# A change to a kernel

A Trainium2 kernel in Tile. Each change is traced through the code before it is run; then its result is given, and at the end why.

## The inputs

From the reference program:

~~~python
D_MODEL = 1024
BATCH = 1
SEQ = 1024
DEPTH = 2
DEC_BATCH = 1
DEC_SEQ = 32
PAST_LEN = 1024
CHUNK = 64
Q_BLOCK = 128
D_MIX = D_MODEL
A_HEADS = 8
A_HALF = 32
A_VDIM = 2 * A_HALF
B_HEADS = 4
B_DIM = 64
B_LEFT_CHUNKS = 8
B_REL_CLIP = 128
C_HEADS = 4
C_NOPE = 64
C_ROPE = 32
C_VDIM = 64
C_Q_LORA = 256
C_KV_LORA = 128
ROPE_THETA = 10000.0
T5_BUCKETS = 32
T5_MAX_DIST = 128
MEM_LEN = 256
M_HEADS = 4
M_DIM = 64
D_FF = 2816
CONV_W = 3
EPS = 1e-6
NEG = -1e30
N_MIX_PRE, N_MIX_POST, N_X_PRE, N_X_POST, N_F_PRE, N_F_POST, N_MEM = 0, 1, 2, 3, 4, 5, 6
N_NORMS = 7
IN_SIZES = (A_HEADS * 2 * A_HALF, A_HEADS * 2 * A_HALF, A_HEADS * A_VDIM,
            B_HEADS * B_DIM, B_HEADS * B_DIM, B_HEADS * B_DIM,
            C_Q_LORA, C_KV_LORA, C_ROPE)
IN_OFFSETS = tuple(int(v) for v in np.cumsum(IN_SIZES)[:-1])
D_IN = sum(IN_SIZES)
kernel_name = 'hybrid_chunk_stream_encoder_step'
~~~

The reference program's inputs, by name, type and shape:

~~~text
x_prompt: float32 [1, 1024, 1024]
x_sample: float32 [1, 32, 1024]
cache_a_k: float32 [2, 1, 1024, 8, 64]
cache_a_v: float32 [2, 1, 1024, 8, 64]
cache_b_k: float32 [2, 1, 512, 4, 64]
cache_b_v: float32 [2, 1, 512, 4, 64]
cache_c_latent: float32 [2, 1, 1024, 128]
cache_c_rope_k: float32 [2, 1, 1024, 32]
cache_mem_k: float32 [2, 1, 256, 4, 64]
cache_mem_v: float32 [2, 1, 256, 4, 64]
state_ffn_conv: float32 [2, 1, 2, 2816]
mem_prompt: float32 [1, 256, 1024]
w_in: float32 [2, 1024, 2720]
w_out: float32 [2, 1024, 1024]
norms: float32 [2, 7, 1024]
diff_lambda: float32 [2, 4, 32]
diff_subln: float32 [2, 64]
t5_bias: float32 [32, 8]
band_rel_bias: float32 [2, 4, 257]
mla_q_norm: float32 [2, 256]
mla_w_uq: float32 [2, 256, 384]
mla_kv_norm: float32 [2, 128]
mla_w_ukv: float32 [2, 128, 512]
w_xq: float32 [2, 1024, 256]
w_mk: float32 [2, 1024, 256]
w_mv: float32 [2, 1024, 256]
w_xo: float32 [2, 256, 1024]
w_gate: float32 [2, 1024, 2816]
w_up: float32 [2, 1024, 2816]
conv_w: float32 [2, 3, 2816]
conv_b: float32 [2, 2816]
w_down: float32 [2, 2816, 1024]
~~~

## The kernel

This version passes the check below. Parts that the changes do not touch are left out, as marked.

~~~python
import math
from collections import deque
from contextlib import ExitStack
import numpy as np
import concourse.bass as bass
import concourse.tile as tile
from concourse import mybir
F32 = mybir.dt.float32
F32R = mybir.dt.float32r
AF = mybir.ActivationFunctionType
ALU = mybir.AluOpType
AX = mybir.AxisListType
DEPTH, S, SD, T = 2, 1024, 32, 1056
KT = 8
FT = 22
MEM = 256
EPS = 1e-6
BIG = 1e30
CH = [(0, 352), (352, 352), (704, 352)]
W = 352
XC = [(i * 264, 264) for i in range(4)]
XW = 264
NQ = S // 128
C_NORM, C_SUB, C_QN, C_KVN, C_CONV, C_STATE = 0, 112, 114, 118, 120, 296
NCST = 384
class Enc:
    pipe = []
    def __init__(self, ctx, tc, io):
        self.tc, self.nc, self.io = tc, tc.nc, io
        self.n = 0
        self.sb = ctx.enter_context(tc.tile_pool(name="sb", bufs=1))
        self.pp = ctx.enter_context(tc.tile_pool(name="pp", bufs=1, space=bass.MemoryType.PSUM))
        self.dr = ctx.enter_context(tc.tile_pool(name="dr", bufs=1, space=bass.MemoryType.DRAM))
    BUFS = dict(X=16, V=4, op=4, vr=1, e0=2, e1=1, s=3, wr=2, wh=3, wl=3, zn=2, ob=2, st=2, qt=3, sm=8,
                strip=2, sst=1, qb=1, sg=1, kn=2, vn=3, sel=3)
    COLS = dict(X=T, V=T, op=T, vr=T + 2, e0=T + 2, e1=T + 2, s=2 * T, wr=1024, wh=1024, wl=1024, zn=3 * W, ob=512, st=XW,
                qt=2 * XW, sm=8, strip=256, sst=160, qb=256, sg=256, kn=128, vn=256, sel=128)
    def t(self, tag, dt=F32):
        self.n += 1
        return self.sb.tile([128, self.COLS[tag]], dt, tag=tag, bufs=self.BUFS[tag], name=f"{tag}_{self.n}")
    def const(self, shape, name, dt=F32):
        return self.sb.tile(shape, dt, tag=name, bufs=1, name=name)
    side = "tr"
    PB = dict(g=2, sc=2, tr=2)
    def ps(self, tag):
        self.n += 1
        cols = 1024 if tag == "sc" else 512
        return self.pp.tile([128, cols], F32, tag=tag, bufs=self.PB[tag], name=f"ps_{tag}_{self.n}")
    def dram(self, shape, name, dt=F32):
        return self.dr.tile(shape, dt, tag=name, bufs=1, name=name)
    def dma(self, out, in_):
        return self.nc.sync.dma_start(out, in_)
    def dma_r(self, out, in_):
        return self.nc.gpsimd.dma_start(out, in_)
# ... lines 55 to 68 left out
    def lo(self, eng, out, in_, hi, scale=None):
        nc = self.nc
        h = hi.bitcast(F32)
        if scale is not None:
            nc.vector.scalar_tensor_tensor(out, in_, scale, h, op0=ALU.mult, op1=ALU.subtract)
        elif eng == "dve":
            nc.vector.tensor_sub(out, in_, h)
        else:
            nc.gpsimd.tensor_sub(out, in_, h)
    def weights(self, src, n=1024, eng="act", rows=128, dest=None):
        raw = self.t("wr")
        self.dma(raw[:rows, :n], src)
        h, lo = dest or (self.t("wh", F32R), self.t("wl", F32R))
        self.hi(eng, h[:rows, :n], raw[:rows, :n])
        self.lo("pool", lo[:rows, :n], raw[:rows, :n], h[:rows, :n])
        return h, lo
    def mm3(self, out, pairs):
        nc = self.nc
        n = len(pairs)
        for i, (wh, wl, xh, xl) in enumerate(pairs):
            nc.tensor.matmul(out, wh, xh, start=(i == 0), stop=False)
            nc.tensor.matmul(out, wh, xl, start=False, stop=False)
            nc.tensor.matmul(out, wl, xh, start=False, stop=(i == n - 1))
    def ln_exp_set(self):
        nc = self.nc
        return nc.scalar.add_instruction(mybir.InstLoadActFuncSet(name=nc.get_next_instruction_name(), act_func_set_id=6))
    def rstd(self, ps, d, r):
        nc = self.nc
        nc.scalar.activation(r, ps, AF.Ln, bias=self.eps, scale=1.0 / d)
        nc.scalar.activation(r, r, AF.Exp, scale=-0.5)
        return r
# ... lines 100 to 114 left out
    def setup(self):
        nc, io = self.nc, self.io
        self.cst = self.const([128, NCST], "cst")
        self.dma(self.cst, io["cst"])
        self.ones = self.const([128, 128], "ones")
        nc.vector.memset(self.ones, 1.0)
        self.small = self.const([128, 8], "small")
        self.eps = self.small[:, 0:1]
        nc.vector.memset(self.eps, EPS)
# ... lines 124 to 151 left out
        p = self.ps("tr")[:8, :384]
# ... lines 153 to 156 left out
    def strip_b(self, l):
        nc = self.nc
        tb, v = self.t("ob"), self.t("ob")[:4, :384]
        self.dma(tb[:4, :257], self.io["band"][l])
        nc.vector.memset(v, 0.0)
        nc.vector.tensor_scalar(v[:, 127:383], tb[:4, 0:256], tb[:4, 0:1], -1.0, op0=ALU.subtract, op1=ALU.mult)
        self.stripB = self.make_strip(v, 4, f"sB{l}")
    def make_strip(self, v, h, name):
        d = self.dram([h, 384], name + "v")
        self.dma(d[:, :], v)
        b = self.dram([h, 128, 384], name)
        s = d[:, :]
        self.dma(b[:, :, :], bass.AP(tensor=s.tensor, offset=s.offset, ap=[[384, h], [0, 128], [1, 384]]))
        return b
    def strip_ap(self, b, h, rows, n, nh=None):
        s = b[:, :, :]
        ap = [[383, rows], [1, n]]
        if nh:
            ap = [[128 * 384, nh]] + ap
        return bass.AP(tensor=s.tensor, offset=s.offset + h * 128 * 384 + 127, ap=ap)
    def strip(self, b, h):
        s = self.t("strip")
        self.dma(s, self.strip_ap(b, h, 128, 256))
        self.nc.gpsimd.memset(s[0:64, 192:256], BIG)
        return s
    def mem_setup(self):
# ... lines 183 to 190 left out
        for l in range(DEPTH):
# ... lines 192 to 194 left out
            for k in range(KT):
# ... lines 196 to 199 left out
                nc.vector.scalar_tensor_tensor(b, mt[k], g, a.bitcast(F32), op0=ALU.mult, op1=ALU.subtract)
                mn.append((a, b))
            yield
            dk = self.dram([128, 2, MEM], f"mk{l}")
            dv = self.dram([128, 2, MEM], f"mv{l}")
            for which, name in ((0, "w_mk"), (1, "w_mv")):
                for m in range(2):
# ... lines 207 to 217 left out
                        q = self.ps("tr")
# ... lines 219 to 223 left out
                    yield
            self.mk.append(dk)
            self.mv.append(dv)
    def gain(self, l, which, k):
        c = C_NORM + l * 56 + which * 8 + k
        return self.cst[:, c : c + 1]
    def prenorm(self, xs, l, which, xh, xl, lo=("pool",), tag="zn"):
        nc = self.nc
        r = self.inv_rms(xs, self.ones, 1024.0, XW, tag=tag)
        for k in range(KT):
            a = self.t("st")
            nc.vector.scalar_tensor_tensor(a, xs[k], self.gain(l, which, k), r, op0=ALU.mult, op1=ALU.mult)
            self.hi("act", xh[k], a)
            self.lo(lo[k % len(lo)], xl[k], a, xh[k])
    def prenorm_late(self, xs, l, which, xh, xl, r=None):
        nc = self.nc
        for k in range(KT):
            g = self.gain(l, which, k)
            nc.scalar.activation(xh[k], xs[k], AF.Identity, scale=g)
            nc.vector.scalar_tensor_tensor(xl[k], xs[k], g, xh[k].bitcast(F32), op0=ALU.mult, op1=ALU.subtract)
            if k % 4 == 3:
                yield
        return self.inv_rms(xs, self.ones, 1024.0, XW, r=r)
    def new_x(self):
        return [self.t("X", F32R) for _ in range(KT)], [self.t("X", F32R) for _ in range(KT)]
    def chunk_pages(self):
        pages = [self.t("X", F32R) for _ in range(4)]
        aps = [[pages[2 * x + k // 4][:, (k % 4) * XW : (k % 4 + 1) * XW] for k in range(KT)] for x in range(2)]
        return aps[0], aps[1]
    def residual(self, src, cs, tag="qt"):
        out = []
        n = self.COLS[tag] // XW
        for k in range(0, KT, n):
            x = self.t(tag).rearrange("p (k c) -> p k c", k=n)
            self.dma(x, src[k : k + n, :, cs].rearrange("k p c -> p k c"))
            out += [x[:, i] for i in range(n)]
        return out
    def postnorm(self, ys, l, which, xs, out, store=None, tag="zn"):
        nc = self.nc
        r = self.inv_rms(ys, self.ones, 1024.0, XW, tag=tag)
        yield
        for k in range(KT):
            nc.vector.scalar_tensor_tensor(ys[k], ys[k], self.gain(l, which, k), r, op0=ALU.mult, op1=ALU.mult)
            (nc.gpsimd if k % 2 else nc.vector).tensor_add(out[k], ys[k], xs[k])
            if store:
                self.dma(store(k), out[k])
            if k == 3:
                yield
    def z_tile(self, l, mt, evac, cols=128):
        wh, wl = self.weights(self.io["w_in"][l, mt])
        for c0, w in CH:
            cs = slice(c0, c0 + w)
            p = self.ps("g")[:cols, :w]
            self.mm3(p, [(wh[:, k * 128 : k * 128 + cols], wl[:, k * 128 : k * 128 + cols], self.Xh[k][:, cs], self.Xl[k][:, cs])
                         for k in range(KT)])
            evac(p, c0, cs)
            yield
    def store2(self, d, hl, cs):
        self.dma(d[:, :, cs].rearrange("x p c -> p x c").bitcast(F32), hl.bitcast(F32))
    def stack(self, d, hl, order, n, cs):
        for i, x in enumerate(order):
            self.dma(d[:, i, :, cs].bitcast(F32), hl[:, x].bitcast(F32))
    def z_q(self, l, mt, scale, d, n):
        def evac(p, c0, cs):
            z = self.t("zn", F32R).rearrange("p (x c) -> p x c", x=3)
            self.hi("act", z[:, 0], p, scale)
            self.lo("dve", z[:, 1], p, z[:, 0], scale)
            self.stack(d, z, (0, 1, 0) if n == 32 else (0, 1), n, cs)
        yield from self.z_tile(l, mt, evac)
    def out_cols(self, dst, raw, c0, first):
        a = max(first, c0)
        if a < c0 + W:
            self.dma(dst[:, a - first : c0 + W - first], raw[:, a - c0 : W])
    def z_k(self, l, mt, dst, first, d, n):
        nc = self.nc
        def evac(p, c0, cs):
            z = self.t("zn", F32R).rearrange("p (x c) -> p x c", x=3)
            raw = z[:, 2].bitcast(F32)
            nc.scalar.activation(raw, p, AF.Copy)
            self.out_cols(dst, raw, c0, first)
            self.hi("dve", z[:, 0], raw)
            self.lo("pool", z[:, 1], raw, z[:, 0])
            self.stack(d, z, (0, 0, 1), n, cs)
        yield from self.z_tile(l, mt, evac)
    def z_v(self, l, mt, dst, first, vn, pages):
        nc = self.nc
        raw = self.t("vr")[:, :T]
        def evac(p, c0, cs):
            nc.scalar.activation(raw[:, cs], p, AF.Copy)
# ... lines 313 to 318 left out
        for j in range(2):
# ... lines 320 to 326 left out
            self.lo("dve", v[:, :, :, 64:128], q4, v[:, :, :, 0:64])
            pages.append(v)
        yield
    def transposes(self, e, kts, e0):
        out = []
        for g in range(0, len(kts), 4):
            q = self.ps("tr")
            for i, (kt, s) in enumerate(kts[g : g + 4]):
                c = (kt - e0) * 128
                self.nc.tensor.transpose(q[:, i * 128 : i * 128 + 128], e[:, c : c + 128], self.ident)
            out.append(q)
        return out
    def split_banks(self, banks, kts, aT, half):
        for q, g in zip(banks, range(0, len(kts), 4)):
            s0, n = kts[g][1], len(kts[g : g + 4])
            q3 = q[:, : n * 128].rearrange("p (k c) -> p k c", k=n)
            oh, ol = (a[:, s0 : s0 + n, half * 128 : half * 128 + 128] for a in aT)
            self.hi("act", oh, q3)
            self.lo("dve", ol, q3, oh)
    def push(self, stages):
        self.pipe.append([0, stages])
        self.step()
    def step(self):
        todo = []
        for u in self.pipe:
            todo += [(place, f) for age, place, f in u[1] if age == u[0]]
            u[0] += 1
        self.pipe = [u for u in self.pipe if any(age >= u[0] for age, _, _ in u[1])]
        for _, f in sorted(todo, key=lambda x: x[0]):
            f()
    def flush(self):
        while self.pipe:
            self.step()
    def finish_unit(self, t, e, P, box, kts, slots, k0, spans, v, tag, out):
        banks = []
        def turn():
            banks.extend(self.transposes(e(), kts, k0))
        def split():
            if t % 2 == 0:
                box.append(self.aT_tile(slots))
            self.split_banks(banks, kts, box[0], t % 2)
        def product():
            a = self.pv_sum(self.pv(v, box[0], spans, tag), slice(0, 64))
            self.dma(out, a)
        return turn, split, product
    def aT_tile(self, n):
        if n <= 4:
            a = self.t("s", F32R)[:, :2048].rearrange("p (x k c) -> p x k c", x=2, k=4)
            return a[:, 0], a[:, 1]
        return [self.t("s", F32R)[:, :2048].rearrange("p (k c) -> p k c", k=8) for _ in range(2)]
    PORDER = (2, 0, 3, 1)
    def pv(self, v, aT, spans, tag="tr"):
        nc = self.nc
        p = self.ps(tag)[:, :256]
        n = len(spans)
        for i, (kt, s, a, b) in enumerate(spans):
            nc.tensor.matmul(p[:, a:b], v(kt), aT[0][:, s, a:b], start=(i == 0), stop=False)
            nc.tensor.matmul(p[:, a:b], v(kt), aT[1][:, s, a:b], start=False, stop=(i == n - 1))
        return p
    def pv_sum(self, p, rows):
        nc = self.nc
        z = self.t("ob")
        tmp = z[0:64, 0:256]
        a = z[rows, 256:512]
        nc.scalar.activation(tmp, p[64:128, :256], AF.Copy)
        nc.vector.tensor_add(a, p[0:64, :256], tmp)
        return a
    def o_split(self, p, hpos, oh, ol, cs):
        r = slice(64 * hpos, 64 * hpos + 64)
        a = self.pv_sum(p, r)
        self.hi("act", oh[r, cs], a)
        self.lo("pool", ol[r, cs], a, oh[r, cs])
    def softmax_tail(self, sc, n, m, e, z):
        self.nc.scalar.activation(e[:, :n], sc, AF.Exp, bias=m, scale=-1.0, accum_out=z)
    def attn_a(self, l, p, qd, kd, pages, od):
        nc = self.nc
        for h2 in range(2):
            h = 2 * p + h2
            head = {}
            for P in self.PORDER:
                box, tiles = [], {}
                spans = [(k, k, 0, 256) for k in range(2 * P + 1)] + [(2 * P + 1, 2 * P + 1, 128, 256)]
                def load(P=P, tiles=tiles, h=h, h2=h2, head=head):
                    if not head:
                        head["strip"] = self.strip(self.stripA, h)
                        for c in range(2):
                            k = head[c] = self.t("op", F32R)
                            self.dma_r(k[:96, :S], kd[2 * h2 + c, :, :, :S].rearrange("x d c -> (x d) c"))
                    qt = tiles["q"] = self.t("qt", F32R)[:, :512].rearrange("p (c q) -> p c q", c=2)
                    self.dma_r(qt[:96], qd[2 * h2 : 2 * h2 + 2, :, :, P * 256 : P * 256 + 256].rearrange("c x d q -> (x d) c q"))
                for t in (2 * P, 2 * P + 1):
                    n = (t + 1) * 128
                    far = max(0, n - 256)
                    w = {}
                    for cs in ((1, 0),) if n <= 512 else ((1,), (0,)):
                        def scores(n=n, far=far, t=t, cs=cs, w=w, tiles=tiles, head=head):
                            slot = self.ps("sc")
                            if 1 in cs:
                                w["sm"] = self.t("sm")
                            sm = w["sm"]
                            sc = {c: slot[:, i * 512 : i * 512 + n] for i, c in enumerate(cs)}
                            w["sc"] = sc
                            qs = slice((t % 2) * 128, (t % 2) * 128 + 128)
                            for c in cs:
                                for a in range(0, n, 512):
                                    b = min(n, a + 512)
                                    nc.tensor.matmul(sc[c][:, a:b], tiles["q"][:96, c, qs], head[c][:96, a:b], start=True, stop=True)
                            if far and len(cs) == 2:
                                nc.vector.tensor_reduce(sm[:, 4:6], slot.rearrange("p (c n) -> p c n", c=2)[:, :, :far],
                                                        axis=AX.X, op=ALU.min)
                            for i, c in enumerate(cs):
                                m = 4 + i
                                if far and len(cs) == 1:
                                    nc.vector.tensor_reduce(sm[:, m : m + 1], sc[c][:, :far], axis=AX.X, op=ALU.min)
                                nc.vector.tensor_tensor_reduce(
                                    sc[c][:, far:n], sc[c][:, far:n], head["strip"][:, 256 - (n - far) : 256], 1.0,
                                    sm[:, m : m + 1] if far else BIG, ALU.add, ALU.min, sm[:, c : c + 1])
                        def weights(n=n, cs=cs, w=w):
                            sm, sc = w["sm"], w.pop("sc")
                            for c in cs:
                                e = w[c] = self.t("e%d" % c)
                                self.softmax_tail(sc[c], n, sm[:, c : c + 1], e, sm[:, 2 + c : 3 + c])
                                nc.vector.reciprocal(sm[:, 2 + c : 3 + c], sm[:, 2 + c : 3 + c])
                                if c:
                                    nc.gpsimd.tensor_scalar(e[:, :n], e[:, :n], sm[:, 3:4], self.nlam[:, l : l + 1],
                                                            op0=ALU.mult, op1=ALU.mult)
                        def combine(n=n, w=w):
                            nc.vector.scalar_tensor_tensor(w[0][:, :n], w[0][:, :n], w["sm"][:, 2:3], w[1][:, :n],
                                                           op0=ALU.mult, op1=ALU.add)
                        stages = [(2, 5, scores), (3, 1, weights)]
                        if t % 2 == 0 and 1 in cs:
                            stages.append((0, 6, load))
                        if 0 in cs:
                            turn, split, product = self.finish_unit(
                                t, lambda w=w: w[0], P, box, [(k, k) for k in range(t + 1)], 2 * P + 2, 0, spans,
                                lambda kt, h2=h2: pages[kt // 4][:, kt % 4, h2, :], "tr",
                                od[64 * h2 : 64 * h2 + 64, P * 256 : P * 256 + 256])
                            stages += [(4, 2, combine), (5, 0, turn), (5, 3, split)]
                            if t % 2:
                                stages.append((6, 4, product))
                        self.push(stages)
                        yield
    def attn_one(self, t, n, k0, get, qkmm, mask, finish, load):
        nc = self.nc
        w = {}
        def scores():
            sc = w["sc"] = self.ps("sc")[:, :n]
            for a in range(0, n, 512):
                b = min(n, a + 512)
                qkmm(sc[:, a:b], k0 * 128 + a, k0 * 128 + b)
            mask(sc, n)
            sm = w["sm"] = self.t("sm")
            strip = get().get("strip")
            if strip is not None:
                far = max(0, n - 256)
                if far:
                    nc.vector.tensor_reduce(sm[:, 4:5], sc[:, :far], axis=AX.X, op=ALU.min)
                nc.vector.tensor_tensor_reduce(sc[:, far:n], sc[:, far:n], strip[:, 256 - (n - far) : 256], 1.0,
                                               sm[:, 4:5] if far else BIG, ALU.add, ALU.min, sm[:, 0:1])
            else:
                nc.vector.tensor_reduce(sm[:, 0:1], sc, axis=AX.X, op=ALU.min)
        def weights():
            sm = w["sm"]
            self.e_tags.rotate(-1)
            e = w["e"] = self.t(self.e_tags[0])
            self.softmax_tail(w.pop("sc"), n, sm[:, 0:1], e, sm[:, 1:2])
            nc.vector.reciprocal(sm[:, 1:2], sm[:, 1:2])
            nc.gpsimd.tensor_scalar(e[:, :n], e[:, :n], sm[:, 1:2], 1.0, op0=ALU.mult, op1=ALU.mult)
        turn, split, product = finish(lambda: w["e"])
        stages = [(2, 5, scores), (3, 1, weights), (self.TURN, 0, turn), (self.TURN, 3, split)]
        if t % 2 == 0:
            stages.append((0, 6, load))
        else:
            stages.append((self.TURN + 1, 4, product))
        self.push(stages)
    TURN = 5
    def attn_b(self, l, p, qd, kd, pages, od):
        nc = self.nc
        for h2 in range(2):
            h = 2 * p + h2
            head = {}
            for P in self.PORDER:
                base = max(0, 2 * P - 4)
                tiles, box = {}, []
                def load(P=P, tiles=tiles, h=h, h2=h2, head=head):
                    if not head:
                        head["strip"] = self.strip(self.stripB, h)
                        kh, kl = head["k"] = [self.t("op", F32R) for _ in range(2)]
                        self.dma_r(kh[:, :S], kd[h2, 0:2, :, :S].rearrange("x d c -> (x d) c"))
                        self.dma_r(kl[:64, :S], kd[h2, 2, :, :S])
                    q = tiles["q"] = self.t("qt", F32R)
                    self.dma_r(q[:, :256], qd[h2, :, :, P * 256 : P * 256 + 256].rearrange("x d c -> (x d) c"))
                lo2 = max(0, 2 * P - 3)
                spans = [(k, k - base, 0, 256) for k in range(lo2, 2 * P + 1)]
                if lo2 > base:
                    spans.append((base, 0, 0, 128))
                spans.append((2 * P + 1, 2 * P + 1 - base, 128, 256))
                for t in (2 * P, 2 * P + 1):
                    def qkmm(out, a, b, t=t, tiles=tiles, head=head):
                        kh, kl = head["k"]
                        qs = tiles["q"][:, (t % 2) * 128 : (t % 2) * 128 + 128]
                        nc.tensor.matmul(out, qs, kh[:, a:b], start=True, stop=False)
                        nc.tensor.matmul(out, qs[:64], kl[:64, a:b], start=False, stop=True)
                    def mask(sc, n, t=t):
                        if t >= 4:
                            nc.vector.memset(sc[64:128, 0:64], BIG)
                    k0 = max(0, t - 4)
                    def finish(e, t=t, P=P, box=box, k0=k0, base=base, spans=spans, h2=h2):
                        return self.finish_unit(
                            t, e, P, box, [(k, k - base) for k in range(k0, t + 1)], 2 * P + 2 - base, k0, spans,
                            lambda kt: pages[kt // 4][:, kt % 4, h2, :], "tr",
                            od[64 * h2 : 64 * h2 + 64, P * 256 : P * 256 + 256])
                    self.attn_one(t, (t - k0 + 1) * 128, k0, lambda head=head: head, qkmm, mask, finish, load)
                    yield
    def attn_c(self, l, h, qd, kd, pages, od):
        nc = self.nc
        head = {}
        def mask(sc, n):
            nc.vector.memset(sc[0:64, n - 64 : n], BIG)
        for P in self.PORDER:
            tiles, box = {}, []
            def load(P=P, tiles=tiles):
                if not head:
                    k = head["k"] = [self.t("op", F32R) for _ in range(2)]
                    for r in range(2):
                        self.dma_r(k[r][:96, :S], kd[r, h, :, :S])
                q = tiles["q"] = self.t("qt", F32R)[:, :512].rearrange("p (x q) -> p x q", x=2)
                self.dma_r(q[:96], qd[:, h, :, P * 256 : P * 256 + 256].rearrange("x d c -> d x c"))
            spans = [(kt, kt, 0, 256) for kt in range(2 * P + 1)] + [(2 * P + 1, 2 * P + 1, 128, 256)]
            for t in (2 * P, 2 * P + 1):
                def qkmm(out, a, b, t=t, tiles=tiles):
                    q, k = tiles["q"], head["k"]
                    qs = slice((t % 2) * 128, (t % 2) * 128 + 128)
                    nc.tensor.matmul(out, q[:96, 0, qs], k[0][:96, a:b], start=True, stop=False)
                    nc.tensor.matmul(out, q[:96, 0, qs], k[1][:96, a:b], start=False, stop=False)
                    nc.tensor.matmul(out, q[:96, 1, qs], k[0][:96, a:b], start=False, stop=True)
                def finish(e, t=t, P=P, box=box, spans=spans):
                    return self.finish_unit(
                        t, e, P, box, [(k, k) for k in range(t + 1)], 2 * P + 2, 0, spans,
                        lambda kt: pages[kt // 2][:, kt % 2, h, :], "tr",
                        od[64 * (h % 2) : 64 * (h % 2) + 64, P * 256 : P * 256 + 256])
                self.attn_one(t, (t + 1) * 128, 0, lambda: head, qkmm, mask, finish, load)
                yield
    def sample_soft(self, Sg, n, pair=None):
        nc = self.nc
        sm = self.t("sm")
        nc.vector.tensor_reduce(sm[:, 0:1], Sg[:, :n], axis=AX.X, op=ALU.min)
        nc.scalar.activation(Sg[:, :n], Sg[:, :n], AF.Exp, bias=sm[:, 0:1], scale=-1.0, accum_out=sm[:, 1:2])
        nc.vector.reciprocal(sm[:, 1:2], sm[:, 1:2])
        d = self.t("sel")
        if pair is None:
            nc.vector.tensor_scalar(d, self.ident, sm[:, 1:2], None, op0=ALU.mult)
            return d
        nc.vector.tensor_scalar(d[0:64, :64], self.ident[0:64, 0:64], sm[0:64, 1:2], None, op0=ALU.mult)
        nc.vector.tensor_scalar(d[64:128, :64], self.ident[64:128, 64:128], sm[64:128, 1:2], pair[64:128],
                                op0=ALU.mult, op1=ALU.mult)
        return d[:, :64]
    def sample_scores(self, Sg, w, mms, c0, strip, n):
        nc = self.nc
        p = self.ps("g")[:, :w]
        for i, (a, b) in enumerate(mms):
            nc.tensor.matmul(p, a, b, start=(i == 0), stop=(i == len(mms) - 1))
        b0 = n - 160 if strip is not None else n
        cut = min(max(b0 - c0, 0), w)
        if cut > 0:
            nc.scalar.activation(Sg[:, c0 : c0 + cut], p[:, :cut], AF.Copy)
        if cut < w:
            s0 = c0 + cut - b0
            nc.vector.tensor_add(Sg[:, c0 + cut : c0 + w], p[:, cut:w], strip[:, s0 : s0 + w - cut])
    def sample_pt(self, Sg, nk, d, m, base=0, new=True, tag="X"):
        nc = self.nc
        per = 512 // m
        a = self.t(tag)[:, : nk * m]
        for k0 in range(0, nk, per):
            n = min(per, nk - k0)
            q = self.ps(self.side)
# ... lines 603 to 614 left out
    def sample_pv(self, parts, nh):
        nc = self.nc
        p = self.ps(self.side)
        for i, (a, v) in enumerate(parts):
            for h in range(nh):
                hs = slice(h * 32, h * 32 + 32)
                nc.tensor.matmul(p[0:64, hs], v(h), a[:, hs], start=(i + h == 0), stop=(i == len(parts) - 1 and h == nh - 1))
        p4 = p[0:64, : nh * 32].rearrange("p (m h q) -> p m h q", h=2, q=32)
        o = self.t("sel")[:, : nh * 16].rearrange("p (m q) -> p m q", q=32)
        nc.scalar.activation(o[0:64], p4[:, :, 0], AF.Copy)
        nc.vector.tensor_copy(o[64:128], p4[:, :, 1])
        return o
    def raw(self, src, rows=128, n=1024, tag="wl"):
        t = self.t(tag)[:rows, :n]
        self.dma(t, src)
        return t
    def sample_a(self, l, p, qd, kd, vn, od):
        nc, io = self.nc, self.io
        k = self.raw(io["cak"][l, p])
        qb = self.t("qb")[:, :128]
        nc.gpsimd.memset(qb, 0.0)
        sg = self.t("sg")
        for i, (d, x) in enumerate(((qd, 0), (qd, 1), (kd, 0), (kd, 2))):
            self.dma(sg[:, 32 * i : 32 * i + 32], d[:, x, :, S:T].bitcast(F32))
        sst = self.t("sst")
# ... lines 640 to 650 left out
        for c0, w, a in ((0, 512, k[:, 0:512]), (512, 512, k[:, 512:1024]), (1024, 32, kn)):
# ... lines 652 to 658 left out
        parts = [(aT[i], lambda h, i=i: v[:, i * 128 + h * 64 : i * 128 + h * 64 + 64]) for i in range(8)]
        parts.append((aN, lambda h: vn[:, h]))
        o = self.sample_pv(parts, 2)
        self.dma(od[:, S:T], o[:, 0])
        yield
    def qb_heads(self, hi, lo):
        qb = self.t("qb")[:, :256].rearrange("p (m c) -> p m c", m=2)
        self.nc.gpsimd.memset(qb, 0.0)
        for h in range(4):
            r = slice(64 * (h % 2), 64 * (h % 2) + 64)
            self.nc.gpsimd.tensor_add(qb[r, h // 2, 32 * h : 32 * h + 32], hi(h // 2)[r], lo(h // 2)[r])
        return qb
    def sample_b(self, l, qds, kds, vn, ods):
        nc, io = self.nc, self.io
        k = self.raw(io["cbk"][l])
        sg = self.t("sg").rearrange("p (a m x c) -> p a m x c", a=2, m=2, x=2)
# ... lines 675 to 678 left out
        sst = self.t("sst")
        self.dma(sst, self.strip_ap(self.stripB, 0, 32, 160, nh=4))
        yield
        qb = self.qb_heads(lambda m: sg[:, 0, m, 0], lambda m: sg[:, 0, m, 1])
# ... lines 683 to 694 left out
        parts = [(aT[i], lambda h, i=i: v[:, i * 256 + h * 64 : i * 256 + h * 64 + 64]) for i in range(4)]
        parts.append((aN, lambda h: vn[:, h]))
        o = self.sample_pv(parts, 4)
        for m in range(2):
# ... lines 699 to 702 left out
        sg = self.t("sg")[:, :128].rearrange("p (m x c) -> p m x c", m=2, x=2)
# ... lines 704 to 710 left out
        qb = self.qb_heads(lambda m: sg[:, m, 0], lambda m: sg[:, m, 1])
# ... lines 712 to 716 left out
        sg = self.t("sg")[:32].rearrange("p (x h c) -> p x h c", x=2, h=4)
# ... lines 718 to 755 left out
    def z_cq(self, l, cq):
        nc = self.nc
        for m in range(2):
            def evac(p, c0, cs, m=m):
                raw = self.t("zn")[:, :W]
                nc.scalar.activation(raw, p, AF.Copy)
                self.dma(cq[m, :, cs], raw)
            yield from self.z_tile(l, 18 + m, evac)
    def z_ckv(self, l, lat, kcd):
        nc, io = self.nc, self.io
        def evac_kv(p, c0, cs):
            z = self.t("zn")
            w = [z[:, i * W : i * W + W] for i in range(3)]
            raw = w[0]
            nc.scalar.activation(raw, p, AF.Copy)
            r = self.inv_rms([raw], self.ones, 128.0, work=w[1:])
            nc.vector.scalar_tensor_tensor(raw, raw, self.cst[:, C_KVN + l : C_KVN + l + 1], r, op0=ALU.mult, op1=ALU.mult)
            self.dma(io["o_lat"][l, :, cs], raw)
            self.dma(lat[:, cs], raw)
# ... lines 775 to 789 left out
        yield from self.z_tile(l, 21, evac_pe, cols=64)
# ... lines 791 to 811 left out
    def c_queries(self, l, cq, out):
# ... lines 813 to 816 left out
        def load(c0, w):
            cs = slice(c0, c0 + w)
            rt = self.t("X").rearrange("p (x c) -> p x c", x=3)
            self.dma(rt[:, 0:2], io["rope"][:, :, cs].rearrange("x p c -> p x c"))
            xp = self.t("X")[:, :T].rearrange("p (x c) -> p x c", x=3)
            self.dma(xp[:, 0:2], cq[:, :, cs].rearrange("m p c -> p m c"))
            return [xp[:, m] for m in range(2)], rt
        nxt = load(*CH[0])
        yield
        for i, (c0, w) in enumerate(CH):
# ... lines 827 to 839 left out
            for i in (2, 3, 0, 1):
# ... lines 841 to 861 left out
                yield
        out.append(qd)
    def c_values(self, ukv, lat):
        nc = self.nc
        (uh, ul), (lath, latl) = ukv, lat
        pages = []
        for j in range(4):
# ... lines 869 to 875 left out
            self.lo("dve", v[:, :, :, 64:128], p4, v[:, :, :, 0:64])
            pages.append(v)
        return pages
    def proj_chunk(self, ws, xs, c0, w, evac, tags=("g",)):
        cs = slice(c0, c0 + w)
        for m in range(KT):
            ms = slice(m * 128, m * 128 + 128)
            p = self.ps(tags[m % len(tags)])[:, :w]
            self.mm3(p, [(wh[:, ms], wl[:, ms], xh[:, cs], xl[:, cs]) for (wh, wl), (xh, xl) in zip(ws, xs)])
            evac(m, p)
            yield
    def accumulate(self, y, first, cs):
        nc = self.nc
        def evac(m, p):
            if first:
                nc.scalar.activation(y[m][:, cs], p, AF.Copy)
            else:
                nc.vector.tensor_add(y[m][:, cs], y[m][:, cs], p)
        return evac
    def proj_group(self, wsrc, xs, y, first, chunks=CH, tags=("g", "tr")):
        ws = [self.weights(s) for s in wsrc]
        for c0, w in chunks:
            self.emit(self.proj_chunk(ws, xs, c0, w, self.accumulate(y, first, slice(c0, c0 + w)), tags))
    def new_y(self):
        return [self.t("V" if m < 4 else "op") for m in range(KT)]
    @staticmethod
    def seq(*gens):
        for g in gens:
            yield from g
    @staticmethod
    def emit(gen):
        for _ in gen or ():
            pass
    @staticmethod
    def chain(*steps):
        for f, *a in steps:
            yield from f(*a) or ()
            yield
    @staticmethod
    def both(*gens):
        live = list(gens)
        while live:
            for g in list(live):
                try:
                    next(g)
                except StopIteration:
                    live.remove(g)
                else:
                    yield
    @staticmethod
    def merge(main, n, fill, steps, rest=False):
        done = 0
        for i, _ in enumerate(main):
            while done < (i + 1) * steps // n:
                next(fill, None)
                done += 1
        if rest:
            for _ in fill:
                pass
    def mix(self, l):
# ... lines 936 to 941 left out
        def a_qk(p):
            yield from self.z_q(l, 3 * p, sa, zA[p][0], 32)
            yield from self.z_k(l, 3 * p + 1, io["o_ak"][l, p], 0, zA[p][1], 32)
        def a_v(p):
            yield from self.z_v(l, 3 * p + 2, io["o_av"][l, p], 0, vnA[32 * p : 32 * p + 32, 0:2], zA[p][2])
        def b_qk(p):
            yield from self.z_q(l, 12 + 3 * p, sb_, zB[p][0], 64)
            yield from self.z_k(l, 13 + 3 * p, io["o_bk"][l, p], 512, zB[p][1], 64)
        def b_v(p):
            yield from self.z_v(l, 14 + 3 * p, io["o_bv"][l, p], 512, vnB[0:32, 2 * p : 2 * p + 2], zB[p][2])
        def attn_a(p):
            qd, kd, pages = zA[p]
            return self.attn_a(l, p, qd, kd, pages, od[p])
        def sample_a(p):
            qd, kd, _ = zA[p]
            yield from self.sample_a(l, p, qd, kd, vnA[32 * p : 32 * p + 32, 0:2], od[p])
        O = {}
# ... lines 959 to 981 left out
        def attn_b(g):
            return self.attn_b(l, g, zB[g][0], zB[g][1], zB[g][2], od[4 + g])
# ... lines 984 to 1000 left out
        def attn_c():
            for h in range(4):
                yield from self.attn_c(l, h, qd, kcd, pages, od[6 + h // 2])
# ... lines 1004 to 1031 left out
        def cols(c):
            return slice(c * XW, c * XW + XW)
        def chunk(c):
            return [t[:, cols(c)] for t in y]
        def a_mm(c):
            return self.proj_chunk(wo, O, c * XW, XW, self.accumulate(y, False, cols(c)), ("g", "sc"))
        def a_post(c):
            ys = chunk(c)
            return self.postnorm(ys, l, 1, self.residual(self.xcur, cols(c)), ys)
        def a_pre(c):
            xh, xl = self.chunk_pages()
            r = yield from self.prenorm_late(chunk(c), l, 2, xh, xl)
            xn[c] = (xh, xl, r)
# ... lines 1045 to 1059 left out
            if not Ox:
                Ox.extend(([self.t("X", F32R) for _ in range(2)], [self.t("X", F32R) for _ in range(2)]))
            qh, ql = q
            aT = self.aT_tile(8)
            for t in (2 * P, 2 * P + 1):
                ts = slice(t * 128, t * 128 + 128)
                sc = self.ps("sc")
                for h in range(4):
                    m, r = h // 2, slice(64 * (h % 2), 64 * (h % 2) + 64)
                    o = sc[:, (h % 2) * 512 + m * 256 :][:, :256]
                    ks = slice(m * 256, m * 256 + 256)
                    nc.tensor.matmul(o, qh[m][r, ts], kh[r, ks], start=True, stop=False)
                    nc.tensor.matmul(o, qh[m][r, ts], kl[r, ks], start=False, stop=False)
                    nc.tensor.matmul(o, ql[m][r, ts], kh[r, ks], start=False, stop=True)
                sm = self.t("sm")
                nc.vector.tensor_reduce(sm[:, 0:4], sc.rearrange("p (h n) -> p h n", h=4), axis=AX.X, op=ALU.min)
                e = self.t("e0")
                for h in range(4):
                    hs = slice(h * 256, h * 256 + 256)
                    nc.scalar.activation(e[:, hs], sc[:, hs], AF.Exp, bias=sm[:, h : h + 1], scale=-1.0,
                                         accum_out=sm[:, 4 + h : 5 + h])
                nc.vector.reciprocal(sm[:, 4:8], sm[:, 4:8])
                for h in range(4):
                    hs = slice(h * 256, h * 256 + 256)
                    nc.gpsimd.tensor_scalar(e[:, hs], e[:, hs], sm[:, 4 + h : 5 + h], 1.0, op0=ALU.mult, op1=ALU.mult)
                yield
                kts = [(i, i) for i in range(8)]
                self.split_banks(self.transposes(e, kts, 0), kts, aT, t % 2)
                yield
            for h in range(4):
                s = 4 * (h % 2) + 2 * (h // 2)
                o = self.pv(lambda kt: v[:, kt, h, :], aT, [(0, s, 0, 256), (1, s + 1, 0, 256)])
                self.o_split(o, h % 2, Ox[0][h // 2], Ox[1][h // 2], slice(P * 256, P * 256 + 256))
                if h % 2:
                    yield
        y2 = {}
        def d_mm(c):
            if not y2:
                y2["w"] = [self.weights(io["w_xo"][l, k]) for k in range(2)]
            s = self.t("s").rearrange("p (k c) -> p k c", k=KT)
            y2[c] = [s[:, k] for k in range(KT)]
            def evac(m, p):
                self.hi("dve" if m % 2 else "act", y2[c][m], p)
            return self.proj_chunk(y2["w"], [(Ox[0][m], Ox[1][m]) for m in range(2)], c * XW, XW, evac, ("g", "sc"))
        x2 = self.dram([KT, 128, T], f"x2_{l}")
        def d_post(c):
            ys = chunk(c)
            return self.postnorm(y2.pop(c), l, 3, ys, ys, lambda k: x2[k, :, cols(c)])
        def d_pre(c):
            if not F:
                F["r"] = self.t("zn")
            F[c] = self.chunk_pages()
            return self.prenorm_late(chunk(c), l, 4, *F[c], r=F["r"][:, cols(c)])
        run = self.chain
        self.emit(run((a_mm, 0), (a_mm, 1), (a_post, 0), (a_pre, 0), (a_mm, 2), (a_post, 1), (a_mm, 3), (b, 0), (a_pre, 1), (a_post, 2)))
        self.merge(run((b, 1), (a_pre, 2), (a_post, 3)), 8, c_att(0), 6, True)
        self.merge(run((b, 2), (a_pre, 3), (b, 3)), 7, c_att(1), 6, True)
        self.merge(self.seq(run((d_mm, 0), (d_post, 0), (d_pre, 0)), self.sample_x(l, q[0], q[1], *Ox)), 19, c_att(2), 6, True)
        self.merge(run((d_mm, 1), (d_post, 1), (d_pre, 1)), 15, c_att(3), 6, True)
        self.ffn(l, F, x2, d_mm, d_post, d_pre)
    def sample_x(self, l, qh, ql, Oh, Ol):
        nc, io = self.nc, self.io
        k = self.raw(io["cmk"][l], n=512)
        v = self.raw(io["cmv"][l], n=512, tag="wh")
        qb = self.qb_heads(*[lambda m, q=q: q[m][:, S:T].bitcast(F32) for q in (qh, ql)])
        Sg = self.t("e0")
        self.sample_scores(Sg, 256, [(qb[:, m], k[:, m * 256 : m * 256 + 256]) for m in range(2)], 0, None, 256)
        yield
        d = self.sample_soft(Sg, 256)
        yield
        aT, _ = self.sample_pt(Sg, 2, d, 128, new=False, tag="ob")
        yield
        o = self.sample_pv([(aT[i], lambda h, i=i: v[:, i * 256 + h * 64 : i * 256 + h * 64 + 64]) for i in range(2)], 4)
        for m in range(2):
            self.hi("act", Oh[m][:, S:T], o[:, m])
            self.lo("pool", Ol[m][:, S:T], o[:, m], Oh[m][:, S:T])
    def ffn(self, l, F, xres, d_mm, d_post, d_pre):
        nc, io = self.nc, self.io
        G = 2
        convo = self.const([128, FT, 4], "convo")
        last = l == DEPTH - 1
        x3 = io["o_y"] if last else self.dram([KT, 128, T], f"x3_{l}")
        hs, gate, up, wts = {}, {}, {}, {}
        def conv_col(f, j):
            c = C_CONV + (l * FT + f) * 4 + j
            return self.cst[:, c : c + 1]
        def unit(w, c, p):
            wh, wl = w
            xh, xl = F[c]
            self.mm3(p, [(wh[:, k * 128 : k * 128 + 128], wl[:, k * 128 : k * 128 + 128], xh[k], xl[k]) for k in range(KT)])
        def gate_unit(f, c):
            if c == 0:
                wts["g", f] = self.weights(io["w_gate"][l, f])
                gate[f] = self.t("vr" if f == 1 else "e1")
            gp = gate[f]
            p = self.ps(("g", "tr")[c % 2])[:, :XW]
            unit(wts["g", f], c, p)
            c0 = c * XW
            a = min(XW, S - c0)
            r = F["r"][:, c0 : c0 + XW]
            ev = nc.vector.tensor_mul(gp[:, c0 : c0 + a], p[:, :a], r[:, :a])
            if a < XW:
                nc.vector.tensor_mul(gp[:, S + 2 : T + 2], p[:, a:XW], r[:, a:XW])
                k = C_STATE + (l * FT + f) * 2
                nc.gpsimd.tensor_copy(gp[:, S : S + 2], self.cst[:, k : k + 2])
        def conv(f):
            gp = gate[f]
            nc.gpsimd.tensor_copy(convo[:, f, 0:2], gp[:, S - 2 : S])
            nc.gpsimd.tensor_copy(convo[:, f, 2:4], gp[:, T : T + 2])
            cv = self.t("e0")[:, :T]
            for a, b, o in ((0, S, 0), (S, T, 2)):
                nc.scalar.activation(cv[:, a:b], gp[:, a + o : b + o], AF.Identity, bias=conv_col(f, 3), scale=conv_col(f, 2))
            for tap in (1, 0):
                d = 2 - tap
                for a, b, o in ((d, S, 0), (S, T, 2)):
                    nc.vector.scalar_tensor_tensor(cv[:, a:b], gp[:, a + o - d : b + o - d], conv_col(f, tap), cv[:, a:b],
                                                   op0=ALU.mult, op1=ALU.add)
            silu = nc.scalar.activation(cv, cv, AF.Silu)
            if f == FT - 1:
                with self.tc.issue_after(silu.ins):
                    self.ln_exp_set()
            nc.gpsimd.tensor_mul(cv, cv, F["r"])
            gate[f] = cv
        def up_weights(f):
            wts["u", f] = self.weights(io["w_up"][l, f])
        def up_unit(f, c):
            if ("u", f) not in wts:
                up_weights(f)
            if c % 2 == 0:
                up[f, c // 2] = self.ps("sc")
            unit(wts["u", f], c, up[f, c // 2][:, (c % 2) * 512 :][:, :XW])
        def hidden(f):
            if f == FT - 1:
                hh, hl = self.t("vr", F32R)[:, :T], self.t("e1", F32R)[:, :T]
            else:
                hb = self.t("s", F32R).rearrange("p (x c) -> p x c", x=2)
                hh, hl = hb[:, 0], hb[:, 1]
            cv = gate[f].rearrange("p (a b c) -> p a b c", a=2, b=2)
            for c in range(2):
                p = up[f, c].rearrange("p (b c) -> p b c", b=2)[:, :, :XW]
                nc.vector.tensor_mul(cv[:, c], cv[:, c], p)
            self.hi("act", hh, gate[f])
            self.lo("pool", hl, gate[f], hh)
            hs[f] = (hh, hl)
        y = None
        def down(g):
            nonlocal y
            if g == 0:
                y = self.new_y()
            self.proj_group([io["w_down"][l, f] for f in range(g * G, g * G + G)],
                            [hs[f] for f in range(g * G, g * G + G)], y, g == 0)
        def seq(*steps):
            for f, a in steps:
                self.emit(f(*a))
        g, u = gate_unit, up_unit
        seq((d_mm, (2,)), (d_post, (2,)), (g, (0, 0)), (d_pre, (2,)), (d_mm, (3,)), (g, (0, 1)), (d_post, (3,)),
            (u, (0, 0)), (u, (0, 1)), (g, (1, 0)), (d_pre, (3,)), (g, (1, 1)), (g, (0, 2)), (u, (0, 2)), (g, (1, 2)),
            (g, (0, 3)), (up_weights, (1,)), (conv, (0,)), (u, (0, 3)), (g, (1, 3)))
        for f in range(FT):
            if f >= 1:
                if f > 1:
                    for c in range(4):
                        gate_unit(f, c)
                conv(f)
                if f % G == 0 and f < FT - 2:
                    down(f // G - 1)
                for c in range(4):
                    up_unit(f, c)
            hidden(f)
        tail = range(FT - 4, FT)
        ws = [self.weights(io["w_down"][l, f], dest=(self.t("e0", F32R), self.t("e0", F32R)) if f == FT - 1 else None)
              for f in tail]
        if not last:
            self.Xh, self.Xl = self.new_x()
        def mm(c):
            cs = slice(c * XW, c * XW + XW)
            return self.proj_chunk(ws, [hs[f] for f in tail], c * XW, XW, self.accumulate(y, False, cs), ("g", "sc"))
        def post(c):
            cs = slice(c * XW, c * XW + XW)
            ys = [t[:, cs] for t in y]
            tag = "zn" if last else ("zn", "zn", "e1", "e0")[c]
            yield from self.postnorm(ys, l, 5, self.residual(xres, cs, "X" if last else "qt"), ys, lambda k: x3[k, :, cs], tag)
            if not last:
                self.prenorm(ys, l + 1, 0, [t[:, cs] for t in self.Xh], [t[:, cs] for t in self.Xl],
                             ("pool", "dve", "pool", "pool"), tag)
        seq((mm, (0,)), (mm, (1,)), (post, (0,)), (mm, (2,)), (post, (1,)), (mm, (3,)), (post, (2,)))
        self.xcur = x3
        def pending(first=()):
            for z in first:
                next(z)
            self.emit(post(3))
            for z in first:
                next(z)
            self.dma(io["o_conv"][l], convo)
        self.pending = pending
    def run(self):
        nc, io = self.nc, self.io
        self.ln_exp_set()
        self.setup()
        self.xcur = io["x"]
        self.Xh, self.Xl = self.new_x()
        xb = [self.t("s").rearrange("p (k c) -> p k c", k=2) for _ in range(2)]
        xs = [xb[k // 2][:, k % 2] for k in range(4)] + [self.t("op") for _ in range(4)]
        def load(c):
            cs = slice(c * XW, c * XW + XW)
            for i in range(2):
                self.dma(xb[i][:, :, cs], io["x"][2 * i : 2 * i + 2, :, cs].rearrange("k p c -> p k c"))
            for k in range(4, KT):
                self.dma(xs[k][:, cs], io["x"][k, :, cs])
        def norm(c):
            cs = slice(c * XW, c * XW + XW)
            self.prenorm([x[:, cs] for x in xs], 0, 0, [t[:, cs] for t in self.Xh], [t[:, cs] for t in self.Xl], ("pool", "dve"))
# ... lines 1272 to 1295 left out
def body(tc, io):
    with ExitStack() as ctx:
        Enc(ctx, tc, io).run()
def _bucket(rel):
    n = np.abs(rel)
    nf = np.maximum(n, 1).astype(np.float32)
    large = 8 + (np.log(nf / np.float32(8)) / np.float32(math.log(16)) * np.float32(8)).astype(np.int32)
    large = np.minimum(large, 15)
    return np.where(rel > 0, 16, 0) + np.where(n < 8, n, large)
def _inputs(i):
    f = np.float32
    i = {k: np.asarray(v) for k, v in i.items()}
    L = DEPTH
    def cols(w):
        n = w.shape[2] // 128
        return w.reshape(L, KT, 128, n, 128).transpose(0, 3, 2, 1, 4).reshape(L, n, 128, 1024)
# ... lines 1312 to 1375 left out
_OUTS = {
# ... lines 1377 to 1387 left out
def _outputs(r):
    L = DEPTH
    def tok(a, lo, hi, *shape):
        b = a.reshape(L, -1, a.shape[-1])[:, :, lo:hi].transpose(0, 2, 1)
        return np.ascontiguousarray(b.reshape((L, 1, hi - lo) + shape))
    y = r["o_y"].reshape(1024, T).T
    conv = r["o_conv"].transpose(0, 3, 2, 1).reshape(L, 1, 4, FT * 128)
    A, B, M = (8, 64), (4, 64), (4, 64)
# ... lines 1396 to 1407 left out
def _build(nc, arrays):
    io = {}
    for k, v in arrays.items():
        io[k] = nc.dram_tensor("i_" + k, v.shape, F32, kind="ExternalInput").ap()
    for k, s in _OUTS.items():
        io[k] = nc.dram_tensor(k, s, F32, kind="ExternalOutput").ap()
    with tile.TileContext(nc, schedule_with_timeline_sim=True) as tc:
        body(tc, io)
def kernel(**inputs):
    import concourse.bacc as _bacc
    from concourse.bass_utils import run_bass_kernel_spmd as _run
    arrays = _inputs(inputs)
    nc = _bacc.Bacc("TRN2", target_bir_lowering=False, num_devices=1)
    _build(nc, arrays)
    r = _run(nc, [{"i_" + k: v for k, v in arrays.items()}], core_ids=[0])
    return _outputs(r.results[0])
~~~

## The check

Each version is built for the chip and then run in the instruction-level simulator with its race detector on. The run must end, and the outputs must be finite and agree with the reference within bounds. A version can fail by a data race, a semaphore race, a deadlock, NaN or inf, wrong values, a read of memory that it has not written, or a refusal by the build. The simulator fills memory that was never written with NaN and refuses most reads of bytes that still belong to an earlier tile. Tile gives a tile its slot at its first write; tiles of one tag take their slots in the order in which the code first writes them, while other ready work may be reordered; a deadlock over slots is found when the kernel is built.

## Change 1, to the kernel above

~~~diff
--- before.py
+++ after.py
@@ -461,9 +461,9 @@
                                 t, lambda w=w: w[0], P, box, [(k, k) for k in range(t + 1)], 2 * P + 2, 0, spans,
                                 lambda kt, h2=h2: pages[kt // 4][:, kt % 4, h2, :], "tr",
                                 od[64 * h2 : 64 * h2 + 64, P * 256 : P * 256 + 256])
-                            stages += [(4, 2, combine), (5, 0, turn), (5, 3, split)]
+                            stages += [(4, 2, combine), (6, 0, turn), (6, 3, split)]
                             if t % 2:
-                                stages.append((6, 4, product))
+                                stages.append((7, 4, product))
                         self.push(stages)
                         yield
     def attn_one(self, t, n, k0, get, qkmm, mask, finish, load):
@@ -499,7 +499,7 @@
         else:
             stages.append((self.TURN + 1, 4, product))
         self.push(stages)
-    TURN = 5
+    TURN = 4
     def attn_b(self, l, p, qd, kd, pages, od):
         nc = self.nc
         for h2 in range(2):
~~~

### Trace

1. The hunks.
 - `attn_a`: `turn` and `split` move from age 5 to 6, `product` from 6 to 7. This touches tags e0 (2 slots), tr (2 PSUM slots), s (3 slots) and ob (2 slots).
 - `TURN` 5 to 4: in `attn_one` (used by `attn_b` and `attn_c`), `turn` and `split` run at age 4 and `product` at 5. Same tags tr, s and ob; the e tile's tag comes from `self.e_tags`. No shape, index or operand changes.

2. Step rule. `push` appends a unit at age 0 and steps once. `step` sorts that step's work by place, and the sort is stable, so the older unit goes first at equal places. A unit pushed at step u runs age k at step u+k.

3. Does B/C read e before it is written? `weights` is at age 3 and `turn` now at age 4, so `w["e"]` exists when `e()` is called. The exp, the reciprocal and the GpSimd scaling are traced before the transposes, and Tile orders them by data. This closes. In `attn_a`, `combine` at age 4 still precedes `turn` at age 6.

4. Does e0 with 2 slots deadlock in `attn_a`? For units in a row that each write e0, e0 of u is written at step u+3, of u+1 at u+4, of u+2 at u+5. `turn` of u now comes at u+6 place 0, so the third exp precedes in code the read that frees its slot. That read needs `combine(u)` at u+4 and a tr slot freed by an earlier `split`; neither needs e0 of u+2. Tile can place this ready work first. The printed code already relies on this: e1 has one slot, yet `weights(u+1)` at u+4 place 1 writes it before `combine(u)` at place 2. No cycle here.

5. s slots inside `attn_a`. PORDER is 2, 0, 3, 1, with slots 6, 2, 8, 4, hence s tiles 2, 1, 2, 1. `split` and `product` shift together, so their order within A is unchanged. The same holds inside B, whose slots are 6, 2, 6, 4. Both close.

6. The boundary from A to B. Ages used to be equal on both sides; now B's `turn` is two ages earlier than A's. Let u be A's last unit. P=1 has n = 384 and 512, so t=2 is unit u-1 and t=3 is unit u. P=3 has n = 896 and 1024, so each t takes two pushes; its last unit is u-2. B's first unit is u+1, P=2, t=4, if nothing flushes in between.
 - P=3 `product` (u-2): step u+5, place 4.
 - A t=2 `turn`, `split` (u-1): step u+5, places 0 and 3.
 - B t=4 `turn`, `split` (u+1): step u+5, places 0 and 3.
 - A P=1 `product` (u): step u+7.

7. Tag order at step u+5. In tr: A t=2 takes one bank (3 tiles), B t=4 two banks (5 tiles in groups of 4), then the `pv` tile of P=3. In s: P=3 holds two tiles, P=1 takes the third, then B wants two, because `aT_tile(6)` exceeds 4.

8. Can those be served? A t=2 is transposed and split into the third s slot, which frees its tr slot. B's two banks then fill both tr slots. The P=3 `pv` needs a tr slot, so it needs B's bank to be read by B's `split`. That split's first write needs an s slot. All three belong to P=3 (freed only by the P=3 `product`) and P=1 (freed only by the `product` at u+7, whose tr tile comes later still). So P=3's product waits on B's split, and B's split on P=3's product. Reordering does not help, since tiles of one tag are first written in code order.

9. Did the old ages avoid this? B's first `turn` was at u+6, while P=3's `product` was at u-2+6 = u+4. Its two s tiles were free by then, and B's split could proceed. The cycle is therefore new.

10. What can undo it: a `flush` between A and B, or another order of the streams. The body of `mix` that drives them is left out, so this is open. The persistent `pipe` and the previously equal ages fit streams that follow each other, without proving it.

11. Data hazards: Tile derives semaphores from accesses, and no access pattern changed, so races, NaN and stale reads have no source here. Column counts are unchanged, so space is too.

12. Weighing: the e0 overlap of step 4 closes; the cycle between tr and s in step 8 is certain on every schedule if B follows A in one pipe. The forecast is a deadlock over slots, found at the build; the remaining doubt is an unseen flush.

Verdict before the run: it deadlocks (chance of passing: 30 in 100).

### Result

The version deadlocked.

~~~text
DeadlockException: Deadlock detected!
Tile qb_1027_5788 (needed by I-5789, InstMemset from kernel.py::635) is waiting for a slot of tag 'qb' of pool 'sb' (bufs=1); all of that tag's slots are held by qb_951_5477.
Tile sst_1029_5795 (needed by I-5796, InstDMACopy from kernel.py::52) is waiting for a slot of tag 'sst' of pool 'sb' (bufs=1); all of that tag's slots are held by sst_953_5484.
Tile sg_1108_6115 (needed by I-6116, InstDMACopy from kernel.py::52) is waiting for a slot of tag 'sg' of pool 'sb' (bufs=1); all of that tag's slots are held by sg_1028_5790.
Tile wr_1591_8175 (needed by I-8176, InstDMACopy from kernel.py::52) is waiting for a slot of tag 'wr' of pool 'sb' (bufs=2); all of that tag's slots are held by wr_1037_5823, wr_1093_6063.
Tile strip_1021_5775 (needed by I-5776, InstDMACopy from kernel.py::52) is waiting for a slot of tag 'strip' of pool 'sb' (bufs=2); all of that tag's slots are held by strip_867_5030, strip_946_5466.
Tile op_1022_5778 (needed by I-5780, InstDMACopy from kernel.py::54) is waiting for a slot of tag 'op' of pool 'sb' (bufs=4); all of that tag's slots are held by op_868_5033, op_869_5034, op_947_5469, op_948_5470.
Tile ps_tr_905_5239 (needed by I-5240, InstMatmult from kernel.py::383) is waiting for a slot of tag 'tr' of pool 'pp' (bufs=2); all of that tag's slots are held by ps_tr_899_5219, ps_tr_900_5224.
Tile s_903_5233 (needed by I-5235, InstActivation from kernel.py::59) is waiting for a slot of tag 's' of pool 'sb' (bufs=3); all of that tag's slots are held by s_875_5056, s_876_5057, s_902_5230.
Tile e0_918_5322 (needed by I-5323, InstActivation from kernel.py::400) is waiting for a slot of tag 'e0' of pool 'sb' (bufs=2); all of that tag's slots are held by e0_882_5106, e0_914_5305.
Tile qt_969_5555 (needed by I-5556, InstDMACopy from kernel.py::54) is waiting for a slot of tag 'qt' of pool 'sb' (bufs=3); all of that tag's slots are held by qt_909_5265, qt_926_5368, qt_949_5473.
[cut]
~~~

## Trying a fix

Step 8, reached through steps 6 and 7, found this fault. The pv tile ps_tr_905 waits behind B's banks ps_tr_899 and ps_tr_900. Their split waits for s_903, while P=3 holds s_875 and s_876, and P=1 holds s_902. A's product at age 7 is the faulty line.

~~~diff
--- before.py
+++ after.py
@@ -464,5 +464,5 @@
                             stages += [(4, 2, combine), (6, 0, turn), (6, 3, split)]
                             if t % 2:
-                                stages.append((7, 4, product))
+                                stages.append((6, 4, product))
                         self.push(stages)
                         yield
~~~

P=3's product now runs at u+4, place 4, behind its own split at place 3 and before B's turn at u+5. P=1 then holds one s tile and B takes two, which fills the three slots exactly. A's later turn and TURN = 4 stay. The remaining risk lies in longer-held e0 tiles, or in left-out work between pushes that shares e0 or tr; the printed orders show no cycle there. Chance of passing: 84 in 100.

The patched version passed the check.

The run confirms that the patched version builds and passes; it was not run on a chip. The patch cures the fault by moving one release ahead of B's first `turn`. It gives up the change's later `product` in `attn_a`, and with it the step between `split` and `product`: both now run at age 6. A's `turn` and `split` at age 6 and `TURN = 4` stay.

## Why change 1 failed

The deciding rule is stated under the check: tiles of one tag are first written in code order, whatever else is reordered. A slot's release may need a tile that the code takes later, as in step 4, but it must not wait, through the slots and the order of any tags, for the very tile that waits for the slot.

Before the change all streams used age 5 for `turn` and age 6 for `product`. A's P=3 `product` then came at u+4, two steps before B's first `turn` at u+6, so its s tiles were free in time.

On a chip. The build stops while the instructions are being ordered, so no program exists and nothing reaches a chip.

The trace in hindsight. The forecast was right. Steps 6 to 8 decided it, and they hold: they placed P=3's `product`, A's t=2 `split` and B's t=4 `split` in step u+5 and derived the circular wait.

Step 10 left open whether a `flush` in the unprinted part of `mix` separates the streams. The message bears out that none does here: the blocked chain runs from A into B in one pipe. B's load also shows in `op_868_5033` and `op_869_5034`, whose adjacent numbers fit B's list, whereas A issues a DMA between its two op tiles.

Step 4's finding that e0 makes no cycle is not contradicted. A tile of e0 is listed as waiting, but the cycle between tr and s suffices without it, and the patched version passes with `turn` in `attn_a` still at age 6.

To carry over. When stage ages change by different amounts for streams that share one software pipe, list, at the handover, every tile that the step takes in code order, and check that no slot's releasing stage waits, through the slots and the order of any tags, for the tile that waits for that slot. A release that needs a later tile is harmless as long as that tile can get its slot.
